# A change to a kernel

A Trainium2 kernel in raw Bass. Each change is traced through the code before it is run; then its result is given, and at the end why.

## The inputs

From the reference program:

~~~python
D_MODEL = 1024
BATCH = 1
SEQ = 256
DEPTH = 2
CHUNK = 64
Q_BLOCK = 128
EPS = 1e-6
N_EVEN = (DEPTH + 1) // 2
N_ODD = DEPTH // 2
A_HEADS = 8
A_NOPE = 64
A_ROPE = 32
A_V = 64
A_Q_LORA = 256
A_KV_LORA = 128
A_THETA = 10000.0
B_HEADS = 8
B_DH = 64
B_LEFT_CHUNKS = 8
B_BAND = B_LEFT_CHUNKS + 1
B_REL_CLIP = 128
EVEN_IN = A_Q_LORA + A_KV_LORA + A_ROPE + 3 * B_HEADS * B_DH
EVEN_MIX = A_HEADS * A_V + B_HEADS * B_DH
C_HEADS = 8
C_DH = 64
C_ROPE = C_DH // 4
ROPE_THETA = 500000.0
C_MIX = C_HEADS * 2 * C_DH
FF_DENSE = 2752
N_EXPERTS = 8
TOP_K = 2
FF_EXPERT = 3584
kernel_name = 'hybrid_mla_band_diffattn_moe_trunk'
_drawn_inputs = setup_inputs
def setup_inputs(seed: int = 0) -> dict:
    key = jax.random.key(seed)
    ks = iter(jax.random.split(key, 40))
    nrm = lambda shape, scale: jax.random.normal(next(ks), shape, jnp.float32) * scale
    gain = lambda shape: 1.0 + nrm(shape, 0.1)
    d = D_MODEL
    x = nrm((BATCH, SEQ, d), 1.0)
    positions = (jax.random.randint(next(ks), (BATCH, 1), 0, 8192, dtype=jnp.int32)
                 + jnp.arange(SEQ, dtype=jnp.int32)[None, :])
    return {
        'x': x,
        'positions': positions,
        'ev_norm_mix': gain((N_EVEN, d)),
        'ev_w_in': nrm((N_EVEN, d, EVEN_IN), d ** -0.5),
        'ev_g_cq': gain((N_EVEN, A_Q_LORA)),
        'ev_g_ckv': gain((N_EVEN, A_KV_LORA)),
        'ev_w_uq': nrm((N_EVEN, A_Q_LORA, A_HEADS, A_NOPE + A_ROPE), A_Q_LORA ** -0.5),
        'ev_w_ukv': nrm((N_EVEN, A_KV_LORA, A_HEADS, A_NOPE + A_V), A_KV_LORA ** -0.5),
        'ev_a_qnorm': gain((N_EVEN, A_NOPE + A_ROPE)),
        'ev_a_knorm': gain((N_EVEN, A_NOPE + A_ROPE)),
        'ev_b_qnorm': gain((N_EVEN, B_DH)),
        'ev_b_knorm': gain((N_EVEN, B_DH)),
        'ev_b_rel_bias': nrm((N_EVEN, B_HEADS, 2 * B_REL_CLIP + 1), 0.5),
        'ev_w_out': nrm((N_EVEN, EVEN_MIX, d), EVEN_MIX ** -0.5),
        'ev_norm_ff': gain((N_EVEN, d)),
        'ev_ff_gate': nrm((N_EVEN, d, FF_DENSE), d ** -0.5),
        'ev_ff_up': nrm((N_EVEN, d, FF_DENSE), d ** -0.5),
        'ev_ff_down': nrm((N_EVEN, FF_DENSE, d), FF_DENSE ** -0.5),
        'od_norm_mix': gain((N_ODD, d)),
        'od_w_qkv': nrm((N_ODD, d, 3 * C_MIX), d ** -0.5),
        'od_c_qnorm': gain((N_ODD, C_DH)),
        'od_c_knorm': gain((N_ODD, C_DH)),
        'od_lam_q1': nrm((N_ODD, C_DH), 0.1),
        'od_lam_k1': nrm((N_ODD, C_DH), 0.1),
        'od_lam_q2': nrm((N_ODD, C_DH), 0.1),
        'od_lam_k2': nrm((N_ODD, C_DH), 0.1),
        'od_c_subnorm': gain((N_ODD, 2 * C_DH)),
        'od_w_out': nrm((N_ODD, C_MIX, d), C_MIX ** -0.5),
        'od_norm_ff': gain((N_ODD, d)),
        'od_router': nrm((N_ODD, d, N_EXPERTS), d ** -0.5),
        'od_ex_gate': nrm((N_ODD, N_EXPERTS, d, FF_EXPERT), d ** -0.5),
        'od_ex_up': nrm((N_ODD, N_EXPERTS, d, FF_EXPERT), d ** -0.5),
        'od_ex_down': nrm((N_ODD, N_EXPERTS, FF_EXPERT, d), FF_EXPERT ** -0.5),
    }
def setup_inputs(seed=0):
    import zlib
    import numpy as np
    out = dict(_drawn_inputs(seed))
    spreads = {}
    factors = {'od_lam_k1': 8.0, 'od_lam_k2': 6.587}
    for name, (base, spread) in spreads.items():
        noise = np.random.default_rng([zlib.crc32(name.encode()), seed]).standard_normal(out[name].shape)
        drawn = base * np.exp(spread * noise) if base else spread * noise
        out[name] = __import__('jax').numpy.asarray(drawn.astype(out[name].dtype))
    for name, factor in factors.items():
        out[name] = (out[name] * factor).astype(out[name].dtype)
    return out
~~~

## The kernel

This version passes the check below. Parts that the changes do not touch are left out, as marked.

~~~python
import math
from contextlib import ExitStack
import numpy as np
import concourse.bass as bass
from concourse import mybir
F32 = mybir.dt.float32
F32R = mybir.dt.float32r
I32 = mybir.dt.int32
ALU = mybir.AluOpType
ACT = mybir.ActivationFunctionType
AX = mybir.AxisListType
P = 128
D = 1024
T = 256
# ... lines 15 to 22 left out
EVEN_IN = A_QL + A_KVL + A_ROPE + 3 * B_HEADS * B_DH
# ... lines 24 to 28 left out
C_HEADS, C_DH, C_ROPE = 8, 64, 16
C_MIX = C_HEADS * 2 * C_DH
C_GROUPS = 2 * C_HEADS
FF = 2752
E = 8
FE = 3584
N = 512
RAW = 7
SPLIT = 3
# ... lines 38 to 40 left out
ECH = FE // N
# ... lines 42 to 61 left out
def weight_stream():
# ... lines 63 to 66 left out
    for j in range(FCH + 1):
        if j < FCH:
            s += [("gate", j, 0), ("gate", j, 1), ("up", j, 0), ("up", j, 1)]
        if j >= 1:
            s += [("down", j - 1, u) for u in range(-(-min(4, FK - 4 * (j - 1)) // 2))]
    s += [("qkv", j, u) for j in range(3 * C_MIX // N) for u in range(2)]
    s += [("out1", 0, u) for u in range(DC // 2)]
    return s
def expert_stream():
    s = []
    for j in range(ECH + 1):
        if j < ECH:
            s += [("gate", j, 0), ("gate", j, 1), ("up", j, 0), ("up", j, 1)]
        if j >= 1:
            s += [("down", j - 1, 0), ("down", j - 1, 1)]
    return s
STREAM = weight_stream()
DENSE = len(STREAM)
EXPERT = expert_stream()
# ... lines 86 to 91 stand in the diff
    return n % NARROW if n < WIDE_FROM else (n - WIDE_FROM) % RAW
def before(n):
    found = [m for m in range(max(0, n - RAW - NARROW), n) if raw_of(m) == raw_of(n)]
    return found[-1] if found else None
def pieces(n):
    kind, j, u = STREAM[n]
    if kind in ("in", "gate", "up", "qkv"):
        total = {"in": EVEN_IN, "gate": FF, "up": FF, "qkv": 3 * C_MIX}[kind]
        return [(P, 0, 4 * min(N, total - j * N))]
# ... lines 101 to 105 left out
    if kind == "down" and (k + 2) * P > FF:
# ... lines 107 to 111 left out
def trunk(nc, w, out):
    with ExitStack() as ctx:
# ... lines 114 to 124 left out
        hT_hi = sb("hT_hi", [P, 4, T], F32R)
        hT_lo = sb("hT_lo", [P, 4, T], F32R)
# ... lines 127 to 198 left out
        u1 = carve(work, 0, TT, 3 * C_MIX)
        qtc, ktc = carve(work, 6144, C_HEADS, T), carve(work, 8192, C_HEADS, T)
        sqc = carve(work, 6144, TT, 2 * C_MIX)
        S1 = 8
        s1 = carve(work, 10240, S1, 384)
        sqo = u1[:, :, 0:C_MIX]
        pt1 = carve(work, C_MIX, 2, 384)
# ... lines 206 to 214 left out
        ps = ctx.enter_context(nc.psum_tensor("ps", [P, 8, N], F32))
# ... lines 216 to 231 left out
        unit_used = sem("unit_used")
# ... lines 233 to 256 left out
        proj_vec = [sem("proj_vec0"), sem("proj_vec1")]
# ... lines 258 to 312 left out
        hT_part = sem("hT_part")
        hT_ready = sem("hT_ready")
        y_act = sem("y_act")
        y_vec = sem("y_vec")
        scatter_psum = sem("scatter_psum")
        scatter_read = sem("scatter_read")
        stored = sem("stored")
        SCORE_BANKS = (0, 1, 6, 7)
# ... lines 321 to 326 stand in the diff
            return SCORE_BANKS[unit % len(SCORE_BANKS)]
        def output_bank(layer, n):
            per, width = (2, 2 * C_DH) if layer else (4, A_V)
            return 4 + n // per % 2, [t * per * width + n % per * width for t in range(TT)]
        n_gains = 17
        n_rows = 9
        IN_J = -(-EVEN_IN // N)
        QKV_J = 3 * C_MIX // N
        def cols(j, total):
            return j * N, min(N, total - j * N)
        def blocks(bank, n=4):
            return ps[:, bank, 0:n * P].rearrange("p (a b) -> p a b", b=P)
# ... lines 339 to 344 left out
        def _(sp):
# ... lines 346 to 362 left out
            def rows(n):
                kind, j, u = STREAM[n]
                if kind in ("in", "gate", "up", "qkv"):
                    src, total = {"in": (w_in, EVEN_IN), "gate": (ff_gate, FF), "up": (ff_up, FF),
                                  "qkv": (w_qkv, 3 * C_MIX)}[kind]
                    a, m = cols(j, total)
# ... lines 369 to 373 left out
                if kind in ("out0", "out1"):
# ... lines 375 to 390 left out
            def load_expert(i, e):
                for q, (kind, j, u) in enumerate(EXPERT):
                    sp.wait_ge(lo_ready, i * len(EXPERT) + DENSE + q - RAW + 1)
                    one = bass.ds(e, 1)
                    if kind == "down":
                        src = ex_down[one, :, 4 * j + 2 * u:4 * j + 2 * u + 2, :]
                    else:
                        src = (ex_gate if kind == "gate" else ex_up)[one, :, 4 * u:4 * u + 4, j * N:(j + 1) * N]
                    r = raw_of(DENSE + q)
                    dst = raw[:, r, :].rearrange("p (k n) -> p k n", k=2 if kind == "down" else 4)
# ... lines 401 to 433 left out
        def _(act):
# ... lines 435 to 450 left out
            def split_to(end):
                for n in range(done[0], min(end, DENSE)):
                    act.wait_ge(landed[raw_of(n)], 16 * landings(n))
                    if n >= SPLIT:
                        act.wait_ge(unit_used, n - SPLIT + 1)
                    for r, a, m in pieces(n):
                        ins = act.activation(w_hi[0:r, n % SPLIT, a:a + m], raw[0:r, raw_of(n), a:a + m], ACT.Copy)
                    ins.then_inc(hi_ready, 1)
                done[0] = max(done[0], end)
            def parts(c, dst, n=N):
                act.wait_ge(scaled_ready, c + 1)
                act.activation(dst, scaled[:, c % 2, 0:n].rearrange("p (a b) -> p a b", b=P), ACT.Copy).then_inc(parts_hi, 1)
# ... lines 463 to 482 left out
            def project(kind, layer, u, total, chunks):
                for j in chunks:
                    a, m = cols(j, total)
                    n = AT[kind, j, 1]
                    split_to(n + SPLIT + 1 if kind != "in" else min(n + SPLIT + 1, AT["out0", 0, 0]))
                    act.wait_ge(unit_used, n + 1)
                    act.activation(u[:, 0, a:a + m], ps[:, 4 + 2 * (j % 2), 0:m], ACT.Copy).then_inc(proj_act[layer], 1)
            def turn_q(f, dst, rows, col):
                act.wait_ge(qk_psum, f + 1)
                act.activation(dst, blocks(f % 4)[0:rows], ACT.Copy, scale=gcol[0:rows, col:col + 1]).then_inc(q_turned, 1)
# ... lines 493 to 498 left out
            def turn_p(head, pt):
# ... lines 500 to 502 left out
                act.activation(pt[:, head % 2, :], ps[:, 2 + head % 2, 0:384], ACT.Copy).then_inc(p_turned, 1)
            def turn_y(layer, half):
                for t in range(TT):
                    f = 2 * half + t
                    act.wait_ge(yT_psum, 4 * layer + f + 1)
                    scale = 1.0 if layer == 0 else gcol[:, G_SUB:G_SUB + 1]
                    act.activation(xT_hi[:, 4 * half:4 * half + 4, t * P:(t + 1) * P], blocks(f), ACT.Copy,
                                   scale=scale).then_inc(yT_hi, 1)
            norm_roots(0)
            split_to(1)
            norm_parts(0, 0)
            split_to(SPLIT)
            load_rows()
            act.wait_ge(rows_landed, 16 * n_rows)
            act.activation(router_hi[:, :, :], router[:, :, :], ACT.Copy).then_inc(router_split, 1)
            act.wait_ge(angles_ready, 1)
            act.activation(trig[:, :, :, :], turns[:, :, :, :], ACT.Sin).then_inc(trig_ready, 1)
            project("in", 0, u0, EVEN_IN, [0])
            act.wait_ge(proj_vec[0], 1)
# ... lines 522 to 527 left out
            for t in range(TT):
                parts(4 + t, cT(hT_hi, t), 3 * P)
            project("in", 0, u0, EVEN_IN, range(1, UP_AFTER))
            act.wait_ge(unit_used, AT["uq", 0, 0] + 1)
            for t in range(TT):
                for m, (a, n) in enumerate(((0, 512), (512, 256))):
                    act.activation(qa[:, t, a:a + n], ps[:, 2 * t + m, 0:n], ACT.Copy).then_inc(up_act, 1)
            split_to(AT["ukv", 0, 0] + SPLIT + 1)
# ... lines 536 to 540 left out
            split_to(AT["in", UP_AFTER, 0] + SPLIT + 1)
# ... lines 542 to 544 left out
            project("in", 0, u0, EVEN_IN, [UP_AFTER])
            act.wait_ge(proj_vec[0], UP_AFTER + 1)
# ... lines 547 to 550 left out
            project("in", 0, u0, EVEN_IN, range(UP_AFTER + 1, IN_J))
# ... lines 552 to 558 left out
            out0 = AT["out0", 0, 0]
            for i in range(A_HEADS + B_HEADS + TURN_LAG):
                if i in (4, 7, 10):
                    split_to(out0 + i // 3)
# ... lines 563 to 568 left out
            split_to(WIDE_FROM + SPLIT - 1)
            norm_roots(1)
            norm_parts(1, 6)
            split_to(WIDE_FROM + SPLIT)
            for j in range(FCH + 1):
                for t in range(TT):
                    if j < FCH:
                        split_to(AT["gate", j, t] + SPLIT + 1)
                    if j >= 1:
                        m = cols(j - 1, FF)[1]
                        whole, s = m // P, TT * (j - 1) + t
                        act.wait_ge(ff_turned, s + 1)
                        if m % P:
                            act.activation(hT_hi[0:m % P, whole, t * P:(t + 1) * P], ps[0:m % P, 3, whole * P:(whole + 1) * P], ACT.Copy)
                        act.activation(hT_hi[:, 0:whole, t * P:(t + 1) * P], blocks(3, whole), ACT.Copy).then_inc(ff_hT_hi, 1)
                if j < FCH:
                    m = cols(j, FF)[1]
                    act.wait_ge(unit_used, AT["gate", j, 1] + 1)
# ... lines 587 to 590 left out
                    split_to(AT["up", j, 1] + SPLIT + 1)
            last_down = AT["qkv", 0, 0] - 1
            split_to(last_down + SPLIT)
            norm_roots(2)
            split_to(last_down + SPLIT + 1)
            norm_parts(2, 10)
            for m in range(2):
                project("qkv", 1, u1, 3 * C_MIX, range(2 * m, 2 * m + 2))
                act.wait_ge(proj_vec[1], 2 * m + 2)
                act.wait_ge(proj_act[1], 2 * m + 2)
                act.activation(sqc[:, :, m * C_MIX:(m + 1) * C_MIX], u1[:, :, m * C_MIX:(m + 1) * C_MIX],
# ... lines 602 to 604 left out
            project("qkv", 1, u1, 3 * C_MIX, range(4, QKV_J))
# ... lines 606 to 627 left out
            split_to(DENSE)
            def split_unit(i, q):
                r = raw_of(DENSE + q)
                act.wait_ge(landed[r], i * (16 * len(EXPERT) // RAW) + 16 * (DENSE_LANDINGS[r] + q // RAW + 1))
                act.wait_ge(unit_used, i * len(EXPERT) + DENSE + q - SPLIT + 1)
                act.activation(w_hi[:, (DENSE + q) % SPLIT, :], raw[:, r, :], ACT.Copy).then_inc(hi_ready, 1)
            def gathered(i):
                for half in range(2):
                    act.wait_ge(scaled_ready, 2 * i + 18 + half + 1)
                    act.activation(xT_hi[:, 4 * half:4 * half + 4, 0:P], scaled[:, half, :].rearrange("p (a b) -> p a b", b=P),
                                   ACT.Copy).then_inc(parts_hi, 1)
            def outputs(i):
                act.wait_ge(unit_used, i * len(EXPERT) + DENSE)
                act.activation(ysb[:, 0:N], ps[:, 6, :], ACT.Copy).then_inc(y_act, 1)
            def expert(i, first_item=False):
                first = i * len(EXPERT) + DENSE
                if not first_item:
                    for q in range(SPLIT):
                        split_unit(i, q)
                    outputs(i)
                for q, (kind, j, u) in enumerate(EXPERT):
                    if q + SPLIT < len(EXPERT):
                        split_unit(i, q + SPLIT)
                    if kind == "gate" and u == 1:
                        if j >= 2:
                            act.wait_ge(prod_done, i * ECH + j - 1)
                        act.wait_ge(unit_used, first + q + 1)
                        act.activation(sil[:, j % 2, :], ps[:, 2 * (j % 2), :], ACT.Silu).then_inc(silu_done, 1)
                    if q == LAST_UP:
# ... lines 657 to 666 stand in the diff
            norm_parts(3, 14)
            split_unit(0, 2)
            act.wait_ge(gate_diff, 1)
            act.activation(gate_s[:, 5, :], gate_s[:, 4, :], ACT.Exp).then_inc(gate_exp, 1)
            gathered(0)
# ... lines 672 to 681 left out
        def _(dve):
# ... lines 683 to 688 left out
            def split_to(end):
                for n in range(done[0], min(end, DENSE)):
                    dve.wait_ge(hi_ready, n + 1)
                    for r, a, m in pieces(n):
                        ins = dve.tensor_tensor(w_lo[0:r, n % SPLIT, a:a + m], raw[0:r, raw_of(n), a:a + m],
                                                w_hi[0:r, n % SPLIT, a:a + m].bitcast(F32), ALU.subtract)
                    ins.then_inc(lo_ready, 1)
                done[0] = max(done[0], end)
            def scale(c, bank, n, first):
                dve.tensor_tensor(scaled[:, c % 2, 0:n * P].rearrange("p (a b) -> p a b", b=P), blocks(bank, n),
                                  gains(first, n, P), ALU.mult).then_inc(scaled_ready, 1)
            def low_part(c, lo, hi, n=4):
                dve.wait_ge(scaled_ready, c + 1)
                dve.wait_ge(parts_hi, c + 1)
                return dve.tensor_tensor(lo, scaled[:, c % 2, 0:n * P].rearrange("p (a b) -> p a b", b=P),
                                         hi.bitcast(F32), ALU.subtract)
            def norm_apply(k, first, c):
                for t in range(TT):
                    col = slice(2 * k + t, 2 * k + t + 1)
                    dve.wait_ge(root_ready, 2 * k + t + 1)
# ... lines 709 to 714 stand in the diff
                        dve.wait_ge(xT_psum, 4 * k + f + 1)
                        if f >= 2:
                            dve.wait_ge(xT_ready, 4 * k + f - 1)
                        scale(c + f, f, 4, first + 4 * (f % 2))
                    if f >= 1:
                        t, half = divmod(f - 1, 2)
                        v = (slice(None), slice(4 * half, 4 * half + 4), slice(t * P, (t + 1) * P))
                        low_part(c + f - 1, xT_lo[v], xT_hi[v]).then_inc(xT_ready, 1)
            def turn_gains():
                dve.wait_ge(gains_turned, 1)
                dve.tensor_copy(gcol[:, :], ps[:, 7, 0:G_ROWS]).then_inc(gains_ready, 1)
                dve.wait_ge(gains_ready, 1)
                dve.tensor_scalar(gcol[:, G_SUB:G_SUB + 1], gcol[:, G_SUB:G_SUB + 1], 1.0 - LAM_INIT, None,
                                  ALU.mult).then_inc(gains_ready, 1)
            def project(kind, layer, u, total, chunks):
                for j in chunks:
                    a, m = cols(j, total)
                    n = AT[kind, j, 1]
                    split_to(n + SPLIT + 1 if kind != "in" else min(n + SPLIT + 1, AT["out0", 0, 0]))
                    dve.wait_ge(unit_used, n + 1)
                    dve.tensor_copy(u[:, 1, a:a + m], ps[:, 5 + 2 * (j % 2), 0:m]).then_inc(proj_vec[layer], 1)
            def rotate(x1, x2, cos, sin, tmp):
                dve.tensor_tensor(tmp[0], x1, cos, ALU.mult)
                dve.tensor_tensor(tmp[1], x2, sin, ALU.mult)
                dve.tensor_tensor(tmp[2], x2, cos, ALU.mult)
                link(dve.tensor_tensor(tmp[3], x1, sin, ALU.mult))
                dve.tensor_tensor(x1, tmp[0], tmp[1], ALU.subtract)
                link(dve.tensor_tensor(x2, tmp[2], tmp[3], ALU.add))
            def turn_k(f, dst, rows, col):
                dve.wait_ge(qk_psum, f + 1)
                dve.tensor_scalar(dst, blocks(f % 4)[0:rows], gcol[0:rows, col:col + 1], None, ALU.mult).then_inc(k_turned, 1)
# ... lines 746 to 756 left out
            def low_y(layer, half):
                for t in range(TT):
                    f = 2 * half + t
                    v = (slice(None), slice(4 * half, 4 * half + 4), slice(t * P, (t + 1) * P))
                    dve.wait_ge(yT_hi, 4 * layer + f + 1)
                    if layer == 0:
                        ins = dve.tensor_tensor(xT_lo[v], blocks(f), xT_hi[v].bitcast(F32), ALU.subtract)
                    else:
                        ins = dve.scalar_tensor_tensor(out=xT_lo[v], in0=blocks(f), scalar=gcol[:, G_SUB:G_SUB + 1],
                                                       in1=xT_hi[v].bitcast(F32), op0=ALU.mult, op1=ALU.subtract)
                    ins.then_inc(yT_ready, 1)
            def add_out(banks, last):
                dve.wait_ge(unit_used, last + 1)
                for n in range(4):
                    t, nn = divmod(n, 2)
                    dve.tensor_tensor(h[:, t, nn * N:(nn + 1) * N], h[:, t, nn * N:(nn + 1) * N],
# ... lines 773 to 801 left out
            split_to(SPLIT)
# ... lines 803 to 814 left out
            project("in", 0, u0, EVEN_IN, [0])
# ... lines 816 to 830 left out
            for t in range(TT):
                low_part(4 + t, cT(hT_lo, t), cT(hT_hi, t), 3).then_inc(c_ready, 1)
            project("in", 0, u0, EVEN_IN, range(1, UP_AFTER))
            dve.wait_ge(unit_used, AT["ukv", 0, 0] + 1)
# ... lines 835 to 837 left out
            split_to(AT["ukv", 0, 0] + SPLIT + 1)
# ... lines 839 to 842 left out
            split_to(AT["in", UP_AFTER, 0] + SPLIT + 1)
# ... lines 844 to 856 left out
            project("in", 0, u0, EVEN_IN, [UP_AFTER])
# ... lines 858 to 879 left out
            project("in", 0, u0, EVEN_IN, range(UP_AFTER + 1, IN_J))
            for t in range(TT):
                turn_k(8 + 2 * t + 1, ktb[:, :, t * P:(t + 1) * P], P, G_BK)
            def head_outputs(layer, g):
                per, width, step = (2, 2 * C_DH, 2) if layer else (4, A_V, 1)
                first = g * per
                dve.wait_ge(pv_done, 16 * layer + first + per)
                if not layer:
# ... lines 888 to 890 left out
                bank = output_bank(layer, first)[0]
# ... lines 892 to 894 left out
            out0 = AT["out0", 0, 0]
            for u in range(A_HEADS + B_HEADS):
                if u in (6, 9, 12):
                    split_to(out0 + u // 3 - 1)
# ... lines 899 to 910 left out
            split_to(WIDE_FROM + 2)
            add_out([4, 5, 6, 7], AT["out0", 0, DC // 2 - 1])
            norm_apply(1, G_FF0, 6)
            split_to(WIDE_FROM + SPLIT)
            for j in range(FCH + 1):
                for t in range(TT):
                    if j < FCH:
                        split_to(AT["gate", j, t] + SPLIT + 1)
                    if j >= 1:
                        m = cols(j - 1, FF)[1]
                        whole, s = m // P, TT * (j - 1) + t
                        dve.wait_ge(ff_hT_hi, s + 1)
                        if m % P:
                            v = (slice(0, m % P), whole, slice(t * P, (t + 1) * P))
                            dve.tensor_tensor(hT_lo[v], ps[0:m % P, 3, whole * P:(whole + 1) * P], hT_hi[v].bitcast(F32), ALU.subtract)
                        v = (slice(None), slice(0, whole), slice(t * P, (t + 1) * P))
                        dve.tensor_tensor(hT_lo[v], blocks(3, whole), hT_hi[v].bitcast(F32), ALU.subtract).then_inc(ff_hT, 1)
                if j < FCH:
                    m = cols(j, FF)[1]
                    split_to(AT["up", j, 0] + SPLIT + 1)
                    dve.wait_ge(unit_used, AT["up", j, 1] + 1)
# ... lines 932 to 934 left out
                    split_to(AT["up", j, 1] + SPLIT + 1)
            last_down = AT["qkv", 0, 0] - 1
            split_to(last_down + SPLIT)
            add_out([4, 5, 6, 7], last_down)
            norm_apply(2, G_MIX1, 10)
            split_to(last_down + SPLIT + 1)
# ... lines 941 to 944 left out
            for m in range(2):
                project("qkv", 1, u1, 3 * C_MIX, range(2 * m + (m > 0), 2 * m + 2))
                part = u1[:, :, m * C_MIX:(m + 1) * C_MIX].rearrange("p t (g d) -> p t g d", d=C_DH)
                dve.wait_ge(u_squared, 2 + m + 1)
                dve.tensor_reduce(part_groups(ss, m), sqc[:, :, m * C_MIX:(m + 1) * C_MIX].rearrange("p t (g d) -> p t g d", d=C_DH),
                                  AX.X, ALU.add).then_inc(u_sums, 1)
                project("qkv", 1, u1, 3 * C_MIX, [2 * m + 2])
# ... lines 952 to 955 left out
                    ins = dve.tensor_tensor(part[:, t], part[:, t], r.unsqueeze(2).to_broadcast([P, C_GROUPS, C_DH]), ALU.mult)
                link(ins)
                for t in range(TT):
                    rot = part[:, t, :, 0:C_ROPE]
                    ins = dve.tensor_tensor(rot, rot, gc_rot[:, m:m + 1, :].to_broadcast([P, C_GROUPS, C_ROPE]), ALU.mult)
# ... lines 961 to 970 stand in the diff
                link(dve.scalar_tensor_tensor(out=coef[:, i, :], in0=psum_l[:, 2 * i, :], scalar=lams[:, 5:6],
                                              in1=rinv[:, 2 * i + 1, :], op0=ALU.mult, op1=ALU.mult))
                a, b = (2 * i) % S1, (2 * i + 1) % S1
                for t, (c0, c1) in enumerate(((0, P), (P, 384))):
                    ins = dve.scalar_tensor_tensor(out=s1[:, a, c0:c1], in0=s1[:, b, c0:c1], scalar=coef[:, i, t:t + 1],
                                                   in1=s1[:, a, c0:c1], op0=ALU.mult, op1=ALU.add)
                ins.then_inc(diff_done, 1)
            for i in range(C_HEADS + DIFF_LAG):
                if i < C_HEADS:
                    for m in range(2):
                        scores(2 * i + m, 16 + 2 * i + m, s1, (2 * i + m) % S1, C_DH ** -0.5, [(0, 384, mask[:, :])],
                               16 + i - S1 // 2 if i >= S1 // 2 else None)
                if i >= DIFF_LAG:
                    difference(i - DIFF_LAG)
                if i in (7, 9):
                    head_outputs(1, (i - 7) // 2)
            def output_norm(half):
                heads = xs[:, :, half * N:(half + 1) * N].rearrange("p t (g d) -> p t g d", d=2 * C_DH)
                squares = sqo[:, :, half * N:(half + 1) * N].rearrange("p t (g d) -> p t g d", d=2 * C_DH)
                dve.wait_ge(o_squared, half + 1)
# ... lines 991 to 1001 left out
            split_to(DENSE)
            add_out([4, 5, 6, 7], AT["out1", 0, DC // 2 - 1])
            def split_unit(i, q):
                dve.wait_ge(hi_ready, i * len(EXPERT) + DENSE + q + 1)
                k = (DENSE + q) % SPLIT
# ... lines 1007 to 1013 stand in the diff
            g, gs = gate_t, gate_s
            def per_token(a):
                return a.unsqueeze(2).to_broadcast([P, TT, E])
            link(dve.tensor_scalar(load8[:, 8, :], slots_f[:, 0:E], -1.0, float(E), ALU.mult, ALU.add))
            keys = load8[:, 8:9, :].to_broadcast([P, TT, E])
# ... lines 1019 to 1080 left out
            def gathered(i):
                for half in range(2):
                    dve.wait_ge(gather_psum, 2 * i + half + 1)
                    dve.tensor_tensor(scaled[:, half, :].rearrange("p (a b) -> p a b", b=P), blocks(2 + half),
                                      gains(G_FF1 + 4 * half, 4, P), ALU.mult).then_inc(scaled_ready, 1)
                for half in range(2):
                    v = (slice(None), slice(4 * half, 4 * half + 4), slice(0, P))
# ... lines 1088 to 1090 left out
            def outputs(i):
                dve.wait_ge(unit_used, i * len(EXPERT) + DENSE)
                dve.tensor_copy(ysb[:, N:D], ps[:, 7, :]).then_inc(y_vec, 1)
            def add_scattered(i, n):
                t, nn = divmod(n, 2)
                dve.wait_ge(scatter_psum, 4 * (i - 1) + n + 1)
                dve.tensor_tensor(h[:, t, nn * N:(nn + 1) * N], h[:, t, nn * N:(nn + 1) * N], ps[:, 2 + n, :],
                                  ALU.add).then_inc(scatter_read, 1)
            def expert(i, first_item=False):
                first = i * len(EXPERT) + DENSE
                if not first_item:
                    for q in range(SPLIT):
                        split_unit(i, q)
                    outputs(i)
                for q, (kind, j, u) in enumerate(EXPERT):
                    if q + SPLIT < len(EXPERT):
                        split_unit(i, q + SPLIT)
                    if not first_item:
                        if 1 <= q <= 4:
                            add_scattered(i, q - 1)
                        if q == 6:
                            dve.wait_ge(scatter_read, 4 * i)
# ... lines 1113 to 1122 stand in the diff
                        dve.wait_ge(unit_used, first + q + 1)
                        dve.tensor_tensor(prod[:, j % 2, :], sil[:, j % 2, :], ps[:, 2 * (j % 2) + 1, :], ALU.mult).then_inc(prod_done, 1)
                    if q == LAST_UP:
                        gathered(i + 1)
            select(0, False).then_inc(sel_ready, 1)
# ... lines 1128 to 1133 stand in the diff
            n_over = dve.value_load(over_i[0:1, SPARE:SPARE + 1], min_val=0, max_val=SPARE)
            for s in range(SPARE):
                with dve.If(n_over > s):
                    expert(E + s)
            outputs(n_over + E)
# ... lines 1139 to 1141 left out
        def _(pe):
            def split(n):
                pe.wait_ge(lo_ready, n + 1)
                k = {"uq": 2, "ukv": 1, "out0": 2, "out1": 2, "down": 2}.get(STREAM[n][0], 4)
                m = pieces(n)[0][2] if len(pieces(n)) == 1 else 2 * D
                return [x[:, n % SPLIT, 0:m].rearrange("p (k n) -> p k n", k=k) for x in (w_hi, w_lo)]
            def product(out, x_hi, x_lo, hi, lo, start, stop):
                pe.matmul(out, x_hi, hi, start=start, stop=False)
                pe.matmul(out, x_hi, lo, start=False, stop=False)
                return pe.matmul(out, x_lo, hi, start=False, stop=stop)
# ... lines 1152 to 1158 left out
            def project(layer, kind, total, k, chunks):
                for j in chunks:
                    m = cols(j, total)[1]
                    for u in range(2):
                        hi, lo = split(AT[kind, j, u])
                        for t in range(TT):
                            if j == 0:
                                pe.wait_ge(xT_ready, 4 * k + 2 * t + u + 1)
                            if u == 0 and layer == 0 and j >= UP_AFTER:
                                pe.wait_ge(up_vec, 2 * (j - UP_AFTER) + t + 1)
                            elif u == 0 and j >= 2:
                                pe.wait_ge((proj_act if t == 0 else proj_vec)[layer], j - 1)
                            tok = slice(t * P, (t + 1) * P)
                            for c in range(4):
                                k8 = 4 * u + c
                                ins = product(ps[:, 4 + (2 * j + t) % 4, 0:m], xT_hi[:, k8, tok], xT_lo[:, k8, tok],
                                              hi[:, c, :], lo[:, c, :], k8 == 0, k8 == DC - 1)
                        ins.then_inc(unit_used, 1)
                        if layer == 0 and (j, u) == (1, 0):
                            turn_compressed()
# ... lines 1179 to 1203 left out
            def weigh_values(layer, n, pt, v, width):
                head = 16 * layer + n
                bank, at = output_bank(layer, n)
                per = 2 if layer else 4
                pe.wait_ge(p_turned, head + 1)
                if n % per == 0 and n >= 2 * per:
                    pe.wait_ge(outputs_ready, 4 * layer + n // per - 1)
                p = pt[:, head % 2, :]
                out0, out1 = (ps[:, bank, a:a + width] for a in at)
                pe.matmul(out0, p[:, 0:P], v(0), start=True, stop=True)
                pe.matmul(out1, p[:, P:2 * P], v(0), start=True, stop=False)
                pe.matmul(out1, p[:, 2 * P:384], v(1), start=False, stop=True).then_inc(pv_done, 1)
            def out_projection(layer):
                def turn(half):
                    if layer:
                        pe.wait_ge(y_ready, half + 1)
                    else:
                        pe.wait_ge(outputs_ready, 2 * half + 2)
                    for t in range(TT):
                        for n in range(4):
                            c = 4 * half + n
                            ins = pe.transpose(ps[:, 2 * half + t, n * P:(n + 1) * P], xs[:, t, c * P:(c + 1) * P], ident[:, :])
                        ins.then_inc(yT_psum, 1)
                turn(0)
                pe.wait_ge(outputs_ready, 4 * layer + 4)
                for u in range(DC // 2):
                    if u == 1:
                        turn(1)
                    pe.wait_ge(yT_ready, 4 * layer + 2 * (u // 2) + 2)
                    hi, lo = split(AT[f"out{layer}", 0, u])
                    for c in range(2):
                        k = 2 * u + c
                        for n in range(4):
                            t, nn = divmod(n, 2)
                            tok, col = slice(t * P, (t + 1) * P), slice(nn * N, (nn + 1) * N)
                            ins = product(ps[:, 4 + n, :], xT_hi[:, k, tok], xT_lo[:, k, tok], hi[:, c, col], lo[:, c, col],
                                          k == 0, k == DC - 1)
                    ins.then_inc(unit_used, 1)
# ... lines 1242 to 1245 left out
            project(0, "in", EVEN_IN, 0, range(UP_AFTER))
            pe.wait_ge(c_ready, TT)
            hi, lo = split(AT["uq", 0, 0])
            for t in range(TT):
                for m, (a, n) in enumerate(((0, 512), (512, 256))):
                    for c in range(2):
                        ins = product(ps[:, 2 * t + m, 0:n], cT(hT_hi, t)[:, c, :], cT(hT_lo, t)[:, c, :],
                                      hi[:, c, a:a + n], lo[:, c, a:a + n], c == 0, c == 1)
            ins.then_inc(unit_used, 1)
            hi, lo = split(AT["ukv", 0, 0])
            for t in range(TT):
                pe.wait_ge(proj_act[0], t + 1)
                pe.wait_ge(proj_vec[0], t + 1)
                for m in range(2):
                    ins = product(ps[:, 4 + 2 * t + m, :], cT(hT_hi, t)[:, 2, :], cT(hT_lo, t)[:, 2, :],
                                  hi[:, 0, m * N:(m + 1) * N], lo[:, 0, m * N:(m + 1) * N], True, True)
            ins.then_inc(unit_used, 1)
            project(0, "in", EVEN_IN, 0, range(UP_AFTER, IN_J))
# ... lines 1264 to 1276 left out
            for i in range(heads + VALUE_LAG):
                if i < A_HEADS:
                    scores(i, lambda t: qta[0:A_QK, i, t * P:(t + 1) * P], lambda n: kta[0:A_QK, i, 0:n])
                elif i < heads:
                    pair, m = divmod(i - A_HEADS, 2)
                    r = slice(m * B_DH, (m + 1) * B_DH)
# ... lines 1283 to 1295 left out
            for j in range(FCH + 1):
                for part, kind in enumerate(("gate", "up")):
                    for u in range(2):
                        if j < FCH:
                            m = cols(j, FF)[1]
                            hi, lo = split(AT[kind, j, u])
                            for t in range(TT):
# ... lines 1303 to 1306 left out
                                if j == 0 and kind == "gate":
                                    pe.wait_ge(xT_ready, 4 + 2 * t + u + 1)
                                tok = slice(t * P, (t + 1) * P)
                                for c in range(4):
                                    k = 4 * u + c
                                    ins = product(ps[:, use % 3, 0:m], xT_hi[:, k, tok], xT_lo[:, k, tok], hi[:, c, :], lo[:, c, :],
                                                  k == 0, k == DC - 1)
                            ins.then_inc(unit_used, 1)
                        if kind == "gate" and j >= 1:
                            m, s = cols(j - 1, FF)[1], TT * (j - 1) + u
# ... lines 1317 to 1323 left out
                if j >= 1:
                    pe.wait_ge(ff_hT, TT * j)
                    for k in range(4 * (j - 1), min(4 * j, FK)):
                        if k % 2 == 0:
                            hi, lo = split(AT["down", j - 1, k % 4 // 2])
                        r = min(P, FF - k * P)
                        for n in range(4):
                            t, nn = divmod(n, 2)
                            tok, col = slice(t * P, (t + 1) * P), slice(nn * N, (nn + 1) * N)
                            ins = product(ps[:, 4 + n, :], hT_hi[0:r, k % 4, tok], hT_lo[0:r, k % 4, tok],
                                          hi[0:r, k % 2, col], lo[0:r, k % 2, col], k == 0, k == FK - 1)
                        if k % 2 == 1:
                            ins.then_inc(unit_used, 1)
            norm_turn(2)
            project(1, "qkv", 3 * C_MIX, 2, range(QKV_J))
            pe.wait_ge(qk_normed, 3)
            for t in range(TT):
                for half in range(2):
                    for m in range(2):
                        turn_heads(12 + 4 * t + 2 * half + m,
                                   lambda n: u1[:, t, m * C_MIX + (4 * half + n) * P:m * C_MIX + (4 * half + n + 1) * P], P)
            pe.wait_ge(q_turned, 10)
            pe.wait_ge(k_turned, 10)
            for i in range(C_HEADS + VALUE_LAG):
                if i < C_HEADS:
                    for m in range(2):
                        r = slice(m * C_DH, (m + 1) * C_DH)
                        scores(16 + 2 * i + m, lambda t: qtc[r, i, t * P:(t + 1) * P], lambda n: ktc[r, i, 0:n])
                if TURN_LAG <= i < C_HEADS + TURN_LAG:
                    n = i - TURN_LAG
                    turn_p(16 + n, diff_done, n + 1, s1, 2 * n % S1)
                if i >= VALUE_LAG:
                    n = i - VALUE_LAG
                    weigh_values(1, n, pt1, lambda t: u1[:, t, 2 * C_MIX + n * P:2 * C_MIX + (n + 1) * P], 2 * C_DH)
# ... lines 1358 to 1361 left out
            for c in range(DC):
                ins = product(ps[0:E, 4, 0:T], router_hi[:, c, :], router_lo[:, c, :], xT_hi[:, c, :], xT_lo[:, c, :],
# ... lines 1364 to 1383 left out
            def scatter(i):
# ... lines 1385 to 1387 left out
                for n in range(4):
                    t, nn = divmod(n, 2)
                    pe.matmul(ps[:, 2 + n, :], wselT[:, t, :], ysb[:, nn * N:(nn + 1) * N], start=True, stop=True).then_inc(scatter_psum, 1)
            def expert(i, first_item=False):
                first = i * len(EXPERT) + DENSE
                def turn(j):
                    pe.wait_ge(prod_done, i * ECH + j + 1)
                    if j >= 2:
                        pe.wait_ge(hT_ready, i * ECH + j - 1)
                    elif not first_item:
                        pe.wait_ge(scatter_read, 4 * (i - 1) + 2 + j + 1)
                    if j == ECH - 1:
                        pe.wait_ge(wselT_ready, i + 1)
                    for n in range(4):
                        ins = pe.transpose(ps[:, 4 + j % 2, n * P:(n + 1) * P], prod[:, j % 2, n * P:(n + 1) * P], ident[:, :])
                    ins.then_inc(turn_done, 1)
# ... lines 1404 to 1411 stand in the diff
                    hi, lo = w_hi[:, k, :], w_lo[:, k, :]
                    if kind == "down":
# ... lines 1414 to 1420 stand in the diff
                        if j >= 2 and u == 0:
                            pe.wait_ge(prod_done if kind == "up" else silu_done, i * ECH + j - 1)
                        if j == 1 and u == 0 and not first_item:
                            pe.wait_ge(scatter_read, 4 * (i - 1) + (kind == "up") + 1)
                        for c in range(4):
                            col = slice(c * N, (c + 1) * N)
                            ins = product(ps[:, bank, :], xT_hi[:, 4 * u + c, 0:P], xT_lo[:, 4 * u + c, 0:P], hi[:, col], lo[:, col],
                                          u == 0 and c == 0, u == 1 and c == 3)
                    ins.then_inc(unit_used, 1)
                    if q == 1 and not first_item:
# ... lines 1431 to 1436 stand in the diff
                            ins = pe.transpose(ps[:, 4, t * P:(t + 1) * P], wsel[:, t, :], ident[:, :])
                        ins.then_inc(wselT_psum, 1)
                        gather(i + 1)
            pe.wait_ge(sel_ready, 1)
            gather(0)
# ... lines 1442 to 1479 left out
~~~

## The check

Each version is built for the chip and then run in the instruction-level simulator with its race detector on. The run must end, and the outputs must be finite and agree with the reference within bounds. A version can fail by a data race, a semaphore race, a deadlock, NaN or inf, wrong values, a read of memory that it has not written, or a refusal by the build. The simulator fills memory that was never written with NaN and refuses most reads of bytes that still belong to an earlier tile. The race detector takes semaphore waits and drains, with what follows from them, as order. Queue order serves between TensorE's matmuls and transposes, except in the row-tile case below; on another engine it does not order a compute instruction's write after an earlier compute instruction's read, whatever the distance. It also counts as data races, when nothing orders them, two engines on one PSUM bank and 32-partition quadrant, reads included; two matmuls from different row tiles of one tiling mode into one bank and quadrant; and two Pool instructions in which different Q7 cores both read or both write the same 16 partitions, the cores being counted from each operand's start partition. A wait on an engine's compute instruction covers its earlier compute instructions. Most reads of SBUF or PSUM bytes last written under another tensor's name are refused, padding included.

## Change 1, to the kernel above

~~~diff
--- before.py
+++ after.py
@@ -86,6 +86,7 @@
 AT = {item: n for n, item in enumerate(STREAM)}
 NARROW = 4
 WIDE_FROM = AT["gate", 0, 0]
+LAST_TURN = EXPERT.index(("down", ECH - 2, 0))
 LAST_UP = EXPERT.index(("up", ECH - 1, 1))
 assert len(EXPERT) % RAW == 0 and len(EXPERT) % SPLIT == 0
 def raw_of(n):
@@ -321,6 +322,8 @@
         DIFF_LAG, TURN_LAG, VALUE_LAG = 2, 3, 5
         def part_groups(x, m):
             return x[:, 0:TT * 2 * C_GROUPS].rearrange("p (t g) -> p t g", t=TT)[:, :, m * C_GROUPS:(m + 1) * C_GROUPS]
+        def side(j):
+            return slice(j % 2 * P, (j % 2 + 1) * P)
         def half_heads(x, half):
             return x[:, 0:TT * C_HEADS].rearrange("p (t g) -> p t g", t=TT)[:, :, half * C_HEADS // 2:(half + 1) * C_HEADS // 2]
         def score_bank(unit):
@@ -657,10 +660,10 @@
                         act.wait_ge(wselT_psum, i + 1)
                         act.activation(wselT, blocks(4, 2), ACT.Copy).then_inc(wselT_ready, 1)
                         gathered(i + 1)
-                    if (kind == "gate" and u == 1 and j >= 1) or (kind == "down" and u == 0 and j == ECH - 1):
-                        m = j - 1 if kind == "gate" else j
+                    if (kind == "gate" and u == 1 and j >= 1) or q == LAST_TURN:
+                        m = j - 1 if kind == "gate" else j + 1
                         act.wait_ge(turn_done, i * ECH + m + 1)
-                        act.activation(hT_hi[:, :, 0:P], blocks(4 + m % 2), ACT.Copy).then_inc(hT_part, 1)
+                        act.activation(hT_hi[:, :, side(m)], blocks(4 + m % 2), ACT.Copy).then_inc(hT_part, 1)
             split_unit(0, 0)
             norm_roots(3)
             split_unit(0, 1)
@@ -709,6 +712,7 @@
                     link(dve.reciprocal(rstd[:, col], root[:, col]))
                     dve.tensor_scalar(xs[:, t, :], h[:, t, :], rstd[:, col], None, ALU.mult).then_inc(xs_ready, 1)
                 if k == 0:
+                    split_to(1)
                     turn_gains()
                 for f in range(5):
                     if f < 4:
@@ -961,10 +965,10 @@
                 link(ins)
                 rotate(part[:, :, :, 0:NF_C], part[:, :, :, NF_C:C_ROPE], cos, sin, rot_c)
             dve.engine_nop().then_inc(qk_normed, 1)
-            project("qkv", 1, u1, 3 * C_MIX, range(5, QKV_J))
             for t in range(TT):
                 for half in range(2):
                     turn_k(12 + 4 * t + 2 * half + 1, ktc[:, 4 * half:4 * half + 4, t * P:(t + 1) * P], P, G_CK)
+            project("qkv", 1, u1, 3 * C_MIX, range(5, QKV_J))
             def difference(i):
                 dve.wait_ge(exp_done, 16 + 2 * i + 2)
                 link(dve.reciprocal(rinv[:, 2 * i:2 * i + 2, :], psum_l[:, 2 * i:2 * i + 2, :]))
@@ -1007,7 +1011,7 @@
                 dve.tensor_tensor(w_lo[:, k, :], raw[:, raw_of(DENSE + q), :], w_hi[:, k, :].bitcast(F32),
                                   ALU.subtract).then_inc(lo_ready, 1)
             norm_apply(3, G_FF1, 14)
-            for q in range(SPLIT):
+            for q in range(SPLIT - 1):
                 split_unit(0, q)
             dve.memset(rank[:, :, ITEMS:ITEMS + 1], FAR)
             dve.memset(comb[:, :, ITEMS:ITEMS + 1], 0.0)
@@ -1113,10 +1117,10 @@
                     if kind == "up" and u == 1 and j == ECH // 2:
                         select(i, True)
                         select(i + 1, False).then_inc(sel_ready, 1)
-                    if (kind == "gate" and u == 1 and j >= 1) or (kind == "down" and u == 0 and j == ECH - 1):
-                        m = j - 1 if kind == "gate" else j
+                    if (kind == "gate" and u == 1 and j >= 1) or q == LAST_TURN:
+                        m = j - 1 if kind == "gate" else j + 1
                         dve.wait_ge(hT_part, i * ECH + m + 1)
-                        dve.tensor_tensor(hT_lo[:, :, 0:P], blocks(4 + m % 2), hT_hi[:, :, 0:P].bitcast(F32),
+                        dve.tensor_tensor(hT_lo[:, :, side(m)], blocks(4 + m % 2), hT_hi[:, :, side(m)].bitcast(F32),
                                           ALU.subtract).then_inc(hT_ready, 1)
                     if kind == "up" and u == 1:
                         dve.wait_ge(silu_done, i * ECH + j + 1)
@@ -1128,6 +1132,7 @@
             spare_items()
             dve.wait_ge(routed, 1)
             gathered(0)
+            split_unit(0, SPLIT - 1)
             expert(0, True)
             with dve.Fori(1, E) as i:
                 expert(i)
@@ -1404,8 +1409,6 @@
                 pe.wait_ge(xg_ready, 2 * i + 2)
                 for q, (kind, j, u) in enumerate(EXPERT):
                     if kind == "down" and u == 0:
-                        if j == ECH - 1:
-                            turn(j)
                         pe.wait_ge(hT_ready, i * ECH + j + 1)
                     pe.wait_ge(lo_ready, first + q + 1)
                     k = (DENSE + q) % SPLIT
@@ -1414,7 +1417,7 @@
                         for c in range(2):
                             for nn in range(2):
                                 col = slice(c * D + nn * N, c * D + (nn + 1) * N)
-                                ins = product(ps[:, 6 + nn, :], hT_hi[:, 2 * u + c, 0:P], hT_lo[:, 2 * u + c, 0:P], hi[:, col], lo[:, col],
+                                ins = product(ps[:, 6 + nn, :], hT_hi[:, 2 * u + c, side(j)], hT_lo[:, 2 * u + c, side(j)], hi[:, col], lo[:, col],
                                               j == 0 and u == 0 and c == 0, j == ECH - 1 and u == 1 and c == 1)
                     else:
                         bank = 2 * (j % 2) + (kind == "up")
@@ -1431,6 +1434,8 @@
                         scatter(i)
                     if kind == "gate" and u == 1 and j >= 1:
                         turn(j - 1)
+                    if q == LAST_TURN:
+                        turn(ECH - 1)
                     if q == LAST_UP:
                         pe.wait_ge(sel_ready, i + 2)
                         for t in range(TT):
~~~

### Trace

1. The hunks, in order.
 - `LAST_TURN = EXPERT.index(("down", ECH - 2, 0))`: a stream index.
 - `side(j)`: token columns 0:128 or 128:256.
 - ACT expert: the last `hT_hi` copy moves to `q == LAST_TURN`; `hT_hi` is indexed by `side(m)`; `turn_done`, `hT_part`, banks 4/5.
 - DVE `norm_apply`: `split_to(1)` before `turn_gains()` when k is 0; `w_lo`, `hi_ready`, `lo_ready`.
 - DVE layer 1: `project("qkv", ..., range(5, QKV_J))` moves behind the four `turn_k`; `ps` banks, `proj_vec[1]`, `k_turned`, `u1`.
 - DVE routing: `split_unit(0, 2)` moves behind `gathered(0)`.
 - DVE expert: the same moves as on ACT, for `hT_lo`; `hT_ready`.
 - PE expert: `turn(6)` leaves the head of down 6 and follows the matmuls of `LAST_TURN`; down reads `side(j)`.

2. Stream numbers. ECH = 3584/512 = 7. q 0..3 is gate/up 0; q 4..9 is gate/up 1 and down 0; six per trip after that; q 34..37 is gate/up 6, 38 and 39 down 5, 40 and 41 down 6. So `LAST_TURN` = 38, `LAST_UP` = 37, and at q 38 `m = j + 1` = 6.

3. Does turn 6 at q 38 deadlock? PE at q 38 waits `hT_ready` 6, given by DVE at q 35, then does down (5,0) and increments `unit_used`. `turn(6)` then waits `prod_done` 7 (DVE at q 37), `hT_ready` 5, and `wselT_ready` i+1 (ACT at q 37, after `wselT_psum` from PE at q 37). ACT at q 38 first runs `split_unit(41)`, which needs `unit_used` first+39; that increment is on down (5,0), before the turn. ACT then waits `turn_done` 7 and DVE waits `hT_part` 7. PE at q 40 waits `hT_ready` 7. All go forward, so there is no cycle here.

4. Does the early copy overwrite data of down 5? Down (5,1) at q 39 still reads `side(5)` = 128:256. The copy for m = 6 writes 0:128, last read by down 4 at q 32 and 33, before turn 6 on PE; `turn_done` 7 covers them. A middle trip, m = 3: written after turn 3 at q 23, while down 1 (q 14, 15) was the last reader of that side. The next item's m = 0 is written after its turn 0, behind down 6. `hT_hi` is `[P, 4, T]` with T = 256, so the columns exist and both sides of each copy are 128×4×128.

5. Bank 4 at turn 6: the `wsel` transposes were read by ACT before `wselT_ready`, and m = 4 was read before `hT_ready` 5. `prod[:, 0]` of the next item is written by DVE after its own `hT_part` 7 wait at q 38. Closed by those waits.

6. `split_to(1)` in `norm_apply(0)`: DVE needs `hi_ready` 1. ACT runs `norm_roots(0)`, `split_to(1)`, and only then `norm_parts(0, 0)`. DVE has already passed `root_ready`, and ACT's unit 0 needs only `landed`. The later `split_to(SPLIT)` resumes from `done[0]` = 1. What SP waits for before loading unit 0 is left out, but the DVE instruction adds nothing to the ACT side. No fault found.

7. `split_unit(0, 2)` after `gathered(0)`: ACT writes that `w_hi` slot before its own `gathered(0)`. PE asks for `lo_ready` of q 2 only inside `expert(0)`. `gather(0)` is behind `sel_ready`. SP needs the count only to refill raw slots for later units. The order of `lo_ready` stays 0, 1, 2. Closed.

8. The qkv move. QKV_J = 3072/512 = 6, so the moved call is j = 5 alone. Its line is `dve.tensor_copy(u[:, 1, a:a + m], ps[:, 5 + 2 * (j % 2), 0:m])`: bank 7. PE writes j = 5 into `4 + (2 * j + t) % 4`, banks 6 and 7, the latter after `proj_vec[1]` 4.
 Can PE finish j = 5 without DVE's call? The DVE call for j = 4 ran `split_to(n + SPLIT + 1)` with n the second unit of j = 4, which includes units n+1 and n+2, both of j = 5. Yes, so `turn_k` is reachable.

9. Do the `turn_k` calls collide with the pending projection? f = 13, 15, 17, 19 give banks 1, 3, 1, 3 by `blocks(f % 4)`. Bank 7 is not among them.

10. Who orders the next write of bank 7 after that DVE read? PE goes from `turn_heads` to `pe.wait_ge(q_turned, 10)` and `pe.wait_ge(k_turned, 10)`, then the score loop. Banks are `SCORE_BANKS[unit % 4]` over (0, 1, 6, 7): units 16, 17, 18, 19 go to banks 0, 1, 6, 7. Unit 19 is i = 1, m = 1, and it writes bank 7.
 Before the change, DVE ran the j = 5 copy ahead of `turn_k`, so `k_turned` 10 covered the read. After it, the tenth `k_turned` comes from the last `turn_k`, ahead of the copy. PE passes both waits while the bank 7 read may still be pending.

11. Could another wait cover it? `proj_vec[1]` reaches 6 with the moved copy, but the printed PE waits on it stop at j−1 = 4. In `project`, j ends at 5. `p_turned`, `diff_done` and the value matmuls come later: `weigh_values` starts at i = VALUE_LAG = 5 and `turn_p` at i = 3, both after unit 19 at i = 1. The body of PE's `scores` is left out. A bank-reuse wait over four banks would make unit 19 need unit 15, a layer 0 unit finished long before, and so would not order it; a specific extra wait there cannot be excluded from print. ACT's bank 6 read is unmoved.

12. Does the late write of `u1[:, 1, 2560:3072]` harm values? PE reads those V columns only after `p_turned`, which descends from `diff_done`, issued by DVE after the copy. A wait on an engine's compute instruction covers its earlier compute instructions, so this part is ordered.

13. Consequence. PE writes scores into bank 7, all quadrants, while DVE copies projection rows from it. The Trainium skill's PSUM page says that TensorE writing and VectorE reading one bank and quadrant together is a collision that the hardware does not arbitrate. The detector needs only the missing order, so timing does not excuse it.

14. Weighing. The expert turns, double-sided `hT`, early split and late split all close. The moved projection drops the order that `k_turned` gave to DVE's read of bank 7 against score unit 19. No deadlock precedes it. The forecast is a data race on PSUM bank 7, with the unprinted waits in `scores` as the only reservation.

Verdict before the run: it fails with a data race (chance of passing: 14 in 100).

### Result

The version failed with a data race.

~~~text
PsumBankConflict: PSUM bank conflict (core 0): PE WRITE(ps) and the earlier DVE READ(ps) both use PSUM bank 7, partitions 0-31, and nothing orders them: the earlier instruction is DVE instruction #324 and engine PE is only synchronized with DVE instructions through #321.
Prior Instruction I-3449 : DVE TensorCopy wait:S[unit_used]>=61 out=[dt.float32@work_set+5632:[[13760, 128], [1, 512]]] in=[dt.float32@ps_set+3584:[[4096, 128], [1, 512]]]  update:S[proj_vec1]++1
Current Instruction I-6700 :  PE Matmult out=[dt.float32@ps_set+3584:[[4096, 128], [1, 128]]] in=[dt.float32@work_set+889088:[[13760, 64], [1, 128]], dt.float32@work_set+887040:[[13760, 64], [1, 128]]] start_tensor_calc=True stop_tensor_calc=True tile_size=(64, 128) tile_position=(64, 0) 
~~~

## Trying a fix

Steps 8 to 11 found this fault. DVE #324 reads at `ps_set+3584` = 7·512 and writes `work_set+5632` = 3072 + 2560, chunk j = 5; PE's bank 7 write is score unit 19. PE needs `proj_vec[1]` at `QKV_J` there, so units 16 to 18 stay early.

~~~diff
--- before.py
+++ after.py
@@ -1354,4 +1354,6 @@
                     for m in range(2):
                         r = slice(m * C_DH, (m + 1) * C_DH)
+                        if i == 1 and m == 1:
+                            pe.wait_ge(proj_vec[1], QKV_J)
                         scores(16 + 2 * i + m, lambda t: qtc[r, i, t * P:(t + 1) * P], lambda n: ktc[r, i, 0:n])
                 if TURN_LAG <= i < C_HEADS + TURN_LAG:
~~~

The sixth `proj_vec[1]` increment sits on the bank 7 copy itself, so unit 19 now follows the read. DVE reaches it after `turn_k` calls whose transposes PE has issued, and its weight splits use slots PE has released, so no cycle is seen. The remaining risk lies in what the race hid: the expert phase was not reached, and a left-out tensor may share bytes with the second half of `hT_hi` or `hT_lo`. That keeps the chance below certainty. Chance of passing: 84 in 100.

The patched version passed the check.

The pass confirms that ordering unit 19 behind the sixth `proj_vec[1]` increment removes the race; the patched version was not run on a chip. The patch cures the fault and keeps every move of the change. It holds unit 19, and what PE issues behind it, until the copy is done. The same wait beside `pe.wait_ge(k_turned, 10)` would also close it, but would hold units 16 to 18 too. The byte sharing that the forecast feared was a guess at left-out lines; the check reported none.

## Why change 1 failed

The rule comes from the check's text: two engines on one PSUM bank and quadrant need an order. The Trainium skill's PSUM page says that a collision raises an error and mostly gives readers wrong data. A run on a chip would be harmed whenever the two overlap. Before the change the copy stood ahead of `turn_k` on DVE, so the `k_turned` wait covered it.

The trace in hindsight. Step 10 decided it: it found that `k_turned` 10 no longer covers the bank 7 read, and it holds.

Step 11 rested on the body of PE's `scores`, which is left out. The message settles that doubt: at unit 19 PE knows DVE only through #321, so no wait there orders the copy. Step 6 left open what SP waits for before loading unit 0. The run got past that point, since the conflict arises in layer 1. The expert moves closed in steps 3 to 5 and the late split closed in step 7 stay in the patched version, whose pass agrees with them in the simulator, though no run tested them alone.

To carry over. When a PSUM read is moved later on its engine's queue, list every semaphore increment it used to precede, and check that the next access to that bank and quadrant on another engine, a read included, still waits, directly or through other waits, for the moved read or for a compute instruction or a drain after it on its engine.
